# A change to a kernel

A Trainium2 kernel in Tile. Each change is traced through the code before it is run; then its result is given, and at the end why.

## The inputs

From the reference program:

~~~python
D_MODEL = 1024
BATCH = 1
SEQ = 512
DEPTH = 2
DEC_BATCH = 8
DEC_SEQ = 4
PAST_LEN = 4096
PAGE_SIZE = 128
N_AB = (DEPTH + 1) // 2
N_SSD = DEPTH // 2
ML_HEADS = 4
ML_DK = D_MODEL // 16
ML_DV = D_MODEL // 8
ML_QK = ML_HEADS * ML_DK
ML_V = ML_HEADS * ML_DV
GLA_HEADS = 4
GLA_DK = D_MODEL // 16
GLA_DV = D_MODEL // 8
GLA_QK = GLA_HEADS * GLA_DK
GLA_V = GLA_HEADS * GLA_DV
GLA_RANK = 16
GLA_TAU = 16.0
MIX_WIDTH = ML_V + GLA_V
AB_SPLITS = (ML_QK, ML_QK, ML_V, ML_V, ML_HEADS, ML_HEADS,
             GLA_QK, GLA_QK, GLA_V, GLA_V, GLA_RANK)
AB_IN = 2 * ML_QK + 2 * ML_V + 2 * ML_HEADS + 2 * GLA_QK + 2 * GLA_V + GLA_RANK
SSD_INNER = 2 * D_MODEL
SSD_HEADDIM = 64
SSD_HEADS = SSD_INNER // SSD_HEADDIM
SSD_STATE = 128
SSD_GROUPS = 4
SSD_HPG = SSD_HEADS // SSD_GROUPS
SSD_CONV = 4
SSD_CONV_DIM = SSD_INNER + 2 * SSD_GROUPS * SSD_STATE
SSD_IN = SSD_INNER + SSD_CONV_DIM + SSD_HEADS
D_FF = 4 * D_MODEL
CHUNK = 64
DN_ALPHA = (2 * DEPTH) ** 0.25
~~~

The reference program's inputs, by name, type and shape:

~~~text
x_prompt: float32 [1, 512, 1024]
x_sample: float32 [8, 4, 1024]
state_mlstm_C: float32 [1, 8, 4, 64, 128]
state_mlstm_n: float32 [1, 8, 4, 64]
state_mlstm_m: float32 [1, 8, 4]
state_gla_S: float32 [1, 8, 4, 64, 128]
state_ssd_h: float32 [1, 8, 32, 64, 128]
state_ssd_conv: float32 [1, 8, 3, 3072]
ab_w_in: float32 [1, 1024, 3096]
ab_ig_bias: float32 [1, 4]
ab_fg_bias: float32 [1, 4]
ab_ml_norm: float32 [1, 512]
ab_gla_wa2: float32 [1, 16, 256]
ab_gla_ba: float32 [1, 256]
ab_gla_norm: float32 [1, 512]
ab_w_out: float32 [1, 1024, 1024]
ssd_w_in: float32 [1, 1024, 5152]
ssd_conv_w: float32 [1, 4, 3072]
ssd_conv_b: float32 [1, 3072]
ssd_dt_bias: float32 [1, 32]
ssd_a_log: float32 [1, 32]
ssd_d: float32 [1, 32]
ssd_norm: float32 [1, 2048]
ssd_w_out: float32 [1, 2048, 1024]
mlp_w1: float32 [2, 1024, 4096]
mlp_w2: float32 [2, 4096, 1024]
ln_mix_g: float32 [2, 1024]
ln_mix_b: float32 [2, 1024]
ln_mlp_g: float32 [2, 1024]
ln_mlp_b: float32 [2, 1024]
~~~

## The kernel

This version passes the check below. Parts that the changes do not touch are left out, as marked.

~~~python
from contextlib import ExitStack, nullcontext
import numpy as np
import concourse.bass as bass
import concourse.tile as tile
from concourse import mybir
from concourse._compat import with_exitstack
F32 = mybir.dt.float32
F32R = mybir.dt.float32r
U32 = mybir.dt.uint32
AF = mybir.ActivationFunctionType
ALU = mybir.AluOpType
AX = mybir.AxisListType
PSUM = bass.MemoryType.PSUM
P = 128
D = 1024
KT = 8
NP = 512
NB, LS = 8, 4
NS = NB * LS
T = NP + NS
TH = T // 2
PB = NP - TH
HALVES = ((0, TH), (TH, T))
ALPHA = 4.0 ** 0.25
EPS = 1e-5
BIG = 1e38
# ... lines 27 to 33 stand in the diff
    one = [(b,) for b in range(8)]
    o = [("out", 0, 6, one[:4]), ("pair", 6), ("out", 0, 6, one[4:]), ("pair", 8),
         ("out", 6, 2, [(0, 1, 2, 3)]), ("pair", 10), ("out", 6, 2, [(4, 5, 6, 7)]), ("pair", 12)]
    for m in range(8, 24, 4):
        o += [("out", m, 4, two[:2]), ("pair", m + 6), ("out", m, 4, two[2:]), ("pair", m + 8)]
    return o[:-1] + [("pair", 28), ("pair", 30), ("last", 24, 8, one)]
MLP = _mlp_order()
def _consts():
# ... lines 42 to 55 left out
    i4 = np.zeros((P, 4)); i4[:4] = np.eye(4)
# ... lines 57 to 92 left out
class WeightStream:
    def __init__(self, tc, raw, hl, bufs):
        self.tc, self.nc, self.raw, self.hl, self.bufs = tc, tc.nc, raw, hl, bufs
        self.blocks, self.tiles, self.done, self.used = [], [], 0, 0
        self.extra, self.extra_phase, self.extra_bufs, self.turn = None, None, 0, 0
        self.pairs = None
        self.cut = [None, None]
# ... lines 100 to 106 left out
    def _emit(self, between=None):
# ... lines 108 to 116 left out
        with self.tc.high_priority(), ExitStack() as after:
# ... lines 118 to 121 left out
            w, hi, lo = (p.tile([P, KT, P], d, tag=n, name=n) for p, d, n in
# ... lines 123 to 144 left out
    def _pair(self, phase, src1, src2):
        nc = self.nc
        V = nc.vector
        r = []
        for src in (src1, src2):
            r.append(self.raw.tile([P, KT, P], F32, tag="wraw", name="wraw"))
# ... lines 151 to 158 left out
        for x in (r[0], sr[:, 0:2].rearrange("p s k c -> p (s k) c"), sr[:, 2:4].rearrange("p s k c -> p (s k) c"), a22):
# ... lines 160 to 162 left out
            hi = pool.tile([P, n, P], F32R, tag="whi" if n == KT else "w4h", name="whi", **kw)
            lo = pool.tile([P, n, P], F32R, tag="wlo" if n == KT else "w4l", name="wlo", **kw)
# ... lines 165 to 171 left out
    def next(self):
        look = self.bufs + (self.extra_bufs if self.extra_phase is not None else 0)
        while self.done < len(self.blocks):
            held = sum(self._size(b) for b in self.blocks[self.used:self.done])
            if held and held + self._size(self.blocks[self.done]) > look:
                break
            if sum(b[0] != self.extra_phase for b in self.blocks[self.used:self.done]) >= self.bufs:
                break
            self._emit()
        t = self.tiles[self.used]
        self.tiles[self.used] = None
        self.used += 1
        return t
@with_exitstack
def trunk_kernel(ctx, tc, a, stages=("ab", "mlp0", "ssd", "mlp1")):
    nc = tc.nc
    V, S, G, TE = nc.vector, nc.scalar, nc.gpsimd, nc.tensor
    cst = ctx.enter_context(tc.tile_pool(name="cst", bufs=1))
    raw = ctx.enter_context(tc.tile_pool(name="raw", bufs=3))
    hl = ctx.enter_context(tc.tile_pool(name="hl", bufs=HLB))
    psd = ctx.enter_context(tc.tile_pool(name="psd", bufs=3, space=PSUM))
    psm = ctx.enter_context(tc.tile_pool(name="psm", bufs=1, space=PSUM))
    def pm(name):
        turn[0] += 1
        k = spare[0] and turn[0] % 5 == 0
        return psm.tile([P, 512], F32, tag="k" if k else "m", name=name, bufs=1 if k else 4)
# ... lines 198 to 200 left out
    ws = WeightStream(tc, raw, hl, HLB)
    for st in stages:
# ... lines 203 to 223 left out
    xf = [None, None]
    xh = [cst.tile([P, KT, TH], F32R, name=f"xh{h}") for h in range(2)]
    xl = [cst.tile([P, KT, TH], F32R, name=f"xl{h}") for h in range(2)]
    ones = cst.tile([P, P], F32, name="ones")
    V.memset(ones, 1.0)
    epsc = cst.tile([P, 1], F32, name="epsc")
    V.memset(epsc, EPS)
    lnp = cst.tile([P, 64], F32, name="lnp")
    def split(hi, lo, src):
        S.copy(hi, src)
        V.tensor_tensor(lo, src, hi.bitcast(F32), ALU.subtract)
    def take_x(pool, bufs=12):
        loaded = [None]
        def part(h, k):
            t = pool.tile([P, 2, TH], F32, tag="ft", name="xin", bufs=bufs)
            loaded[0] = nc.sync.dma_start(out=t, in_=a["xT"][h, :, k:k + 2]).ins
            split(xh[h][:, k:k + 2], xl[h][:, k:k + 2], t)
        order = {mybir.EngineType.SP, mybir.EngineType.Activation, mybir.EngineType.DVE}
        with tc.high_priority(), tc.manual_schedule(engines=order):
            ws._emit([lambda k=k: part(0, k) for k in range(0, KT, 2)])
            ws.ahead(HEAD)
            for k in range(0, KT, 2):
                part(1, k)
        nc.sync.dma_start(out=lnp, in_=a["lnp"])
        return loaded[0]
    def new_xf(pool, src):
# ... lines 250 to 257 stand in the diff
        while not ready.issuperset(keys):
            yield 0
    def launch(gen, lane="norm"):
        lanes.setdefault(lane, []).append([next(gen), gen])
    def advance(q):
        q[0][0] = next(q[0][1], None)
        if q[0][0] is None:
            q.pop(0)
    def tick():
        for q in lanes.values():
# ... lines 268 to 272 left out
        while key not in ready:
# ... lines 274 to 276 left out
    def flush():
        while any(lanes.values()):
            for q in lanes.values():
                if q:
                    advance(q)
    def dense(w, rhs, kt, hf, evac, k0=0, ps=None):
        if ps is None:
            ps = psd.tile([P, 512], F32, tag="d", name="psd")
        n = kt * 3
        i = 0
        hi, lo = w
        for k in range(k0, k0 + kt):
            rh, rl = rhs(k, hf)
            for wt, rt in ((hi, rh), (hi, rl), (lo, rh)):
                tick()
                last[0] = TE.matmul(ps[:, :TH], wt[:, k, :], rt, start=i == 0, stop=i == n - 1).ins
                i += 1
        if evac is not None:
            with tc.high_priority():
                evac(hf, ps[:, :TH])
    def xrhs(k, hf):
        return xh[hf][:, k, :], xl[hf][:, k, :]
    def phase(ntile, rhs, kt, evac, head=0, tail=0, after=None):
        def group(ms):
            wt = [ws.next() for _ in ms]
            for hf in range(2):
                for m, w in zip(ms, wt):
                    dense(w, rhs, kt, hf, lambda h, p, m=m: evac(m, h, p))
                if after is not None and ms[-1] == ntile - 1:
                    after(hf)
        if head:
            group(list(range(head)))
        for m in range(head, ntile - tail):
# ... lines 310 to 368 stand in the diff
            for wt, bt in ((w[0], b[0]), (w[0], b[1]), (w[1], b[0])):
                tick()
                last[0] = TE.matmul(ps, wt[:, k], bt[:, k], start=first and n == 0, stop=n == 11, skip_group_check=not first).ins
                n += 1
    def mlp(l, phase_, outer, xp, out):
        own = outer.enter_context(ExitStack())
        pool = outer.enter_context(tc.tile_pool(name=phase_, bufs=1, reuse_waits="tile"))
        tp = own.enter_context(tc.tile_pool(name="t" + phase_, bufs=1, reuse_waits="tile"))
        ws.lend(own.enter_context(tc.tile_pool(name="hlt" + phase_, bufs=HLM, reuse_waits="tile")), phase_, HLM)
        ws.pairs = tp
# ... lines 379 to 381 left out
            tr = xp.tile([P, KT, TH], F32, tag="lnq", name="tsum", bufs=1)
# ... lines 383 to 403 left out
        def act(m, hf, x, r=None):
            c0, c1 = HALVES[hf]
# ... lines 406 to 440 left out
        def hrhs(m):
            def rhs(k, hf):
                c0, c1 = HALVES[hf]
                return hid[m + k][0][:, c0:c1], hid[m + k][1][:, c0:c1]
            return rhs
        phase(HEADM, xrhs, KT, act, head=HEADM)
        take_sums()
        for kind, m, *r in MLP:
            if kind == "pair":
                if m == 30:
                    ws.lend(None, None, 0)
                pair(m)
                continue
            n, blocks = r
# ... lines 455 to 462 stand in the diff
            todo = []
            for bs in blocks:
                w = ws.next()
                todo += zip(bs, w if len(bs) > 1 else [w])
                if whole and bs is not blocks[-1]:
                    continue
                for hf, (b, wb) in ([(h, x) for h in range(2) for x in todo] if whole else [(h, x) for x in todo for h in range(2)]):
                    dense(wb, hrhs(m), n, hf, lambda h, p, b=b: ev(b, h, p))
                todo = []
# ... lines 472 to 474 left out
    def ab(pool):
# ... lines 476 to 486 left out
        hstk, i4, hmask, seqm = C("hstk"), C("i4"), C("hmask"), C("seqm")
        selr = pool.tile([P, 4, P], F32R, name="selr", bufs=1)
        selt = pool.tile([P, 4, P], F32, tag="sc", name="selt", bufs=4)
# ... lines 490 to 508 left out
        def sc(name, shape=(P, NP)):
            return pool.tile(list(shape), F32, tag="sc", name=name, bufs=4)
        def small(name, shape, tag=None, bufs=1):
            return pool.tile(list(shape), F32, tag=tag or name, name=name, bufs=bufs)
# ... lines 513 to 520 left out
        gate = ft("gate")
        fm = {}
        vt = {}
        vraw = {}
        def tokmajor(key, h):
# ... lines 526 to 536 left out
            if h == 3:
# ... lines 538 to 540 left out
                st = pool.tile([P, 130], F32, tag="vstk", name="vstk", bufs=2)
# ... lines 542 to 545 left out
        def evac(m, hf, ps):
            key = order[m]
            c0, c1 = HALVES[hf]
# ... lines 549 to 572 left out
        order = [("gate", 0)] + [(k, i) for k, n in (("gq", 2), ("gk", 2), ("gv", 4), ("mq", 2), ("mk", 2),
                                                     ("mv", 4), ("gg", 4), ("mo", 4)) for i in range(n)]
        def head_out(mx, key, h, sT, enm=None):
# ... lines 576 to 628 left out
        def final_state(kdt, key, outs):
            for q in range(2):
# ... lines 631 to 635 left out
                st = pool.tile([P, 130], F32, tag="pst", name="pst", bufs=2)
# ... lines 637 to 640 left out
        def sample(key, q_, ksT, kstk, w, wl0, cols, den):
# ... lines 642 to 656 left out
            c0 = []
# ... lines 658 to 663 left out
            nv = num[:, :P].rearrange("p (h t) -> p h t", h=4)
# ... lines 665 to 703 left out
            mu = pm("smu")
            TE.matmul(mu[:, :P], ones, y, start=True, stop=True)
            V.scalar_tensor_tensor(y, mu[:, :P], -1.0 / 128, y, ALU.mult, ALU.add)
            sq = small("ssq", [P, P])
            S.activation(sq, y, AF.Square)
            yield W["s"]
            var = pm("svar")
# ... lines 711 to 726 left out
        gla = {}
        def gla_decay():
            gla["A"] = []
            for q in range(2):
                A = ft("A")
                t = ft("lat")
                for hf in range(2):
                    c0, c1 = HALVES[hf]
                    p = pm("la")
                    TE.matmul(p[:, :TH], wa2[:, q * P:(q + 1) * P], gate[:, c0:c1], start=True, stop=True)
                    S.activation(t[:, c0:c1], p[:, :TH], AF.Abs, bias=ba[:, q:q + 1])
                    V.tensor_scalar(A[:, c0:c1], p[:, :TH], ba[:, q:q + 1], 0.0, ALU.add, ALU.min)
                S.activation(t, t, AF.Exp, scale=-1.0)
                S.activation(t, t, AF.Ln, bias=1.0)
                V.tensor_tensor(t, A, t, ALU.subtract)
                V.tensor_tensor_scan(out=A, data0=C("rmask"), data1=t, initial=0.0, op0=ALU.mult, op1=ALU.add)
                gla["A"].append(A)
                yield W["dec"]
# ... lines 745 to 759 stand in the diff
            for q in range(2):
                sT = gla["sT"][q] = pool.tile([P, 10, 2, P], F32, tag="sT", name="sT", bufs=2)
                qm = pool.tile([P, 2, NP], F32, tag="z4", name="qm", bufs=2)
                for e in range(2):
                    S.activation(qm[:, e], Q[q][:, :NP], AF.Identity, scale=hm[:, e:e + 1])
                yield W["sc"]
                for e in range(2):
                    p = pm("gd")
                    for b in range(4):
                        TE.matmul(p[:, b * P:(b + 1) * P], K[q][:, b * P:(b + 1) * P], qm[:, e, b * P:(b + 1) * P],
# ... lines 770 to 772 left out
                for L in LEVELS[::-1] + (128, 256):
# ... lines 774 to 804 left out
                    else:
                        for i in range(2):
                            p = pm("gs")
                            TE.matmul(p, z[:, i * P:(i + 1) * P], zq.rearrange("p e t -> p (e t)"), start=True, stop=True)
                            S.copy(sT[:, 5 + 2 * i:7 + 2 * i], p.rearrange("p (e b t) -> p b e t", e=2, b=2))
                kd = sc("kd")
                S.activation(kd, A[q][:, :NP], AF.Exp, bias=gla_last(q), scale=-1.0 / 16)
                V.tensor_tensor(kd, kd, K[q][:, :NP], ALU.mult)
                yield W["kd"]
                p = pm("kdt")
                for b in range(4):
                    TE.transpose(p[:, b * P:(b + 1) * P], kd[:, b * P:(b + 1) * P], ident)
# ... lines 817 to 822 stand in the diff
                with hold():
                    for q in range(2):
                        As, Qs, Ks = A[q][:, NP:], Q[q][:, NP:], K[q][:, NP:]
                        if L:
                            F = small("sF", [P, NS])
                            Fv = F.rearrange("p (n u l) -> p n u l", u=2, l=L)
                            Asv = As.rearrange("p (n u l) -> p n u l", u=2, l=L)
                            V.tensor_tensor(F.rearrange("p (n c) -> p n c", c=2 * L), As.rearrange("p (n c) -> p n c", c=2 * L),
                                            Asv[:, :, 0, L - 1:L].broadcast_to([P, NS // (2 * L), 2 * L]), ALU.subtract)
                            S.activation(Fv[:, :, 1], Fv[:, :, 1], AF.Exp, scale=1.0 / 16)
                            S.activation(Fv[:, :, 0], Fv[:, :, 0], AF.Exp, scale=-1.0 / 16)
                            V.tensor_tensor(zq[:, q], F, Qs, ALU.mult)
                            for e in range(2):
                                V.scalar_tensor_tensor(z[:, q, 2 * q + e], Ks, hm[:, e:e + 1], F, ALU.mult, ALU.mult)
                        else:
# ... lines 838 to 844 stand in the diff
                if L:
# ... lines 846 to 868 stand in the diff
            wl0 = small("gwl0", [P, 2, NB], bufs=1)
            kz = small("gkz", [P, 2, 4, NS], bufs=1)
            G.memset(kz, 0.0)
            kstk = small("gkstk", [P, 2, P], bufs=1)
            for q in range(2):
                with hold():
                    As = A[q][:, NP:].rearrange("p (b t) -> p b t", t=LS)
                    last = As[:, :, LS - 1:LS]
                    S.activation(w[:, q], A[q][:, NP:], AF.Exp, scale=1.0 / 16)
                    S.activation(wl0[:, q, :, None], last, AF.Exp, scale=1.0 / 16)
                    d = small("gdl", [P, NB, LS])
# ... lines 880 to 889 left out
        ml = {}
        def ml_gates():
            rw = pool.tile([P, T], F32, name="rw", bufs=1)
# ... lines 893 to 898 left out
            with hold():
# ... lines 900 to 914 left out
                ms = small("ms", [4, NB])
                V.tensor_copy(ms, m[:, NP + LS - 1::LS])
                nc.sync.dma_start(out=a["s_m"], in_=ms)
                enm = uw[64:68]
                S.activation(enm, m, AF.Exp, scale=-1.0)
                ml["enm"] = enm
                wl = uw[32:36]
                V.tensor_scalar(wl[:, :NP], u[:, :NP], M[:, NP - 1:NP], None, ALU.subtract)
                Ms = M[:, NP:].rearrange("p (b t) -> p b t", t=LS)
                V.tensor_tensor(wl[:, NP:].rearrange("p (b t) -> p b t", t=LS), u[:, NP:].rearrange("p (b t) -> p b t", t=LS),
                                Ms[:, :, LS - 1:LS].broadcast_to([4, NB, LS]), ALU.subtract)
                S.activation(wl, wl, AF.Exp)
                nM = uw[96:100]
                V.tensor_scalar(nM, M, -1.0, None, ALU.mult)
                nMs = small("nMs", [4, NS])
                wi = small("wi", [4, NB, LS])
                V.tensor_tensor(wi, m0[:, :, None].broadcast_to([4, NB, LS]), Ms, ALU.subtract)
                S.activation(wi, wi, AF.Exp)
                wl0 = pool.tile([4, NB], F32, name="wl0", bufs=1)
# ... lines 934 to 939 stand in the diff
                TE.transpose(p[:, b_ * P:(b_ + 1) * P], uw[:, b_ * P:(b_ + 1) * P], ident)
# ... lines 941 to 956 stand in the diff
            sv = pool.tile([P, 256], F32, name="sv", bufs=1)
            V.tensor_copy(sv[:, :20], p[:, :20])
            V.tensor_copy(sv[:, 32:256], p[:, 32:256])
            ml["sv"] = sv
        def ml_head(h):
            q, e = h // 2, h % 2
            cols = ml["cols"]
            bc = row_bc(h)
            if e == 0:
                ml["E"] = pool.tile([P, 2, 10, P], F32, tag="sT", name="E", bufs=2)
            E = ml["E"][:, e]
# ... lines 968 to 976 left out
            K, Q = fm["mk", q], fm["mq", q]
# ... lines 978 to 1006 left out
        def ml_samples():
            sv = ml["sv"]
            K, Q = [fm["mk", i] for i in range(2)], [fm["mq", i] for i in range(2)]
# ... lines 1010 to 1018 left out
            E = small("sE", [P, NS])
# ... lines 1020 to 1023 left out
            for q in range(2):
                yield W["kd"]
# ... lines 1026 to 1028 left out
            w = sv[:, 64:128].rearrange("p (q t) -> p q t", q=2)
            wl0 = sv[:, 4:20].rearrange("p (q b) -> p q b", q=2)
            yield from sample("m", Q, E, kstk, w, wl0, None, sv[:, 128:256])
        def gla_lane():
            gla["cg"] = []
            yield from need(("gate", 0))
            yield W["dec"]
# ... lines 1036 to 1047 stand in the diff
        def ml_lane():
            ml["cg"] = []
            yield from need(("gate", 0))
            yield from ml_gates()
            yield from need("gla", ("mq", 1), ("mk", 1), "mvt")
            rows_bc(ml["nM"][:, :NP])
            ready.add("mscores")
            yield from pipeline([ml_head(h) for h in range(4)], W["mr"], (3, 0, 1, 2))
            ready.add("mheads")
            yield from ml_last()
# ... lines 1058 to 1063 stand in the diff
                dense(w, xrhs, KT, hf, lambda h, p, m=m: evac(m, h, p))
        for m, key in enumerate(order[:-4]):
            if m >= HEAD:
                w = ws.next()
                for hf in range(2):
                    dense(w, xrhs, KT, hf, lambda h, p, m=m: evac(m, h, p))
            if key[0] in ("gv", "mv"):
                launch(tokmajor(key[0][0], key[1]), "v")
        tails = [ws.next() for _ in range(4)]
        for hf in range(2):
# ... lines 1074 to 1092 left out
    def ssd(pool, ypool, dram, right, ahead, consts):
        conv = ExitStack()
        cpool = conv.enter_context(tc.tile_pool(name="conv", bufs=1, side="right", reuse_waits="tile"))
# ... lines 1096 to 1101 left out
        ng, dsk = ypool.tile([P, 16], F32, name="ng", bufs=1), prm[:, 136:152]
# ... lines 1103 to 1107 left out
        rows = pool.tile([P, T], F32, tag="E", name="rows", bufs=2)
# ... lines 1109 to 1112 left out
        dec = pool.tile([P, 32, 4], F32, name="dec", bufs=1)
# ... lines 1114 to 1122 left out
                t = pool.tile([P, 4, TQ], F32, tag="fm", name="dtq", bufs=4)
# ... lines 1124 to 1130 left out
        def dt_rows():
            v, e, s_, p_ = (sb[n] for n in "vesp")
# ... lines 1133 to 1153 left out
            s_, v = rows[96:128], dw
            V.tensor_scalar(v, dt, nA, -1.0, ALU.mult, ALU.mult)
            rm = pool.tile([32, T], F32, tag="fm", name="rm", bufs=4)
# ... lines 1157 to 1190 left out
        def ev_conv(m, out):
            st = {}
# ... lines 1193 to 1203 left out
            def post():
# ... lines 1205 to 1207 left out
                G.tensor_copy(cv0[:, m], cis[:, :, 4:7])
                n = NC - 3
                acc = cpool.tile([P, NC], F32, tag="acc", name="acc", bufs=2)
                S.activation(acc[:, :n], ci[:, :n], AF.Identity, scale=cw[:, m, 0:1], bias=cw[:, m, 4:5])
                for w in range(1, 4):
                    V.scalar_tensor_tensor(acc[:, :n], ci[:, w:w + n], cw[:, m, w:w + 1], acc[:, :n], ALU.mult, ALU.add)
                v4 = acc[:, NX:].rearrange("p (b t) -> p b t", t=7)[:, :, :LS]
                o4 = out[:, NP:].rearrange("p (b t) -> p b t", t=LS)
                S.activation(out[:, :NP], acc[:, :NP], AF.Tanh)
                S.activation(o4, v4, AF.Tanh)
# ... lines 1218 to 1224 stand in the diff
            heads = slice(8 * g, 8 * g + 8)
            yield W["sg"]
            yield from need("dt")
            Bt = pool.tile([P, 5, P], F32, tag="Bt", name="Bt", bufs=1)
            p = pm("Btp")
            for b in range(4):
                TE.transpose(p[:, b * P:(b + 1) * P], Bf[:, b * P:(b + 1) * P], ident)
            S.copy(Bt[:, 0:4], p.rearrange("p (b c) -> p b c", b=4))
# ... lines 1233 to 1236 left out
            def scores(b):
                n = P if b < 4 else NS
                tk = slice(b * P, b * P + n)
                if b < 4:
                    E = tls[b] = pool.tile([P, 8, P], F32, tag="E", name="E", bufs=2)
                else:
                    tls[b] = pool.tile([P, 8, NS], F32, tag="E4", name="E4", bufs=1)
                    E = tls[b][:NS]
# ... lines 1245 to 1279 left out
            def state(b):
                E, ec, z, xw = tls[b]
# ... lines 1282 to 1300 left out
            def outputs(b):
                E, ec, z, xw = tls.pop(b)
# ... lines 1303 to 1329 left out
            for o, s_, d in ((Bs, Bt[:NS, 4], 1), (Xs, xw[:NS], 2)):
                S.copy(o[0:32], s_)
                other, lo = (o[64:96], o[32:64]) if d == 1 else (o[32:64], o[64:96])
# ... lines 1333 to 1336 left out
        def samples(g, X, outputs, z, Bs, Xs):
# ... lines 1338 to 1365 left out
            V.tensor_tensor(z[64:].rearrange("p (h c) -> p h c", h=8), it[64:].rearrange("p (h c) -> p h c", h=8),
                            ecs[64:, heads, None].broadcast_to([64, 8, 64]), ALU.mult)
            yield W["so"]
            outputs(4)
            ready.add(("Y", g))
        def ev_z(g, j):
            def ev(hf, ps):
                c0, c1 = HALVES[hf]
                th = ypool.tile([P, TH], F32, tag="zt", name="zt", bufs=2)
                with tc.issue_after(tanh[0]) if g == 3 else nullcontext():
# ... lines 1376 to 1435 stand in the diff
            Y[g] = ypool.tile([P, 4, T], F32, tag="Y", name="Y", bufs=4)
            evs = [ev_conv(4 * g + j, Y[g][:, j]) for j in range(4)]
            if g == 0:
                evs = [(ev_dt, dt_rows)] + evs
                wt = ahead or [(ws.next(), None) for _ in range(HEAD)]
                for hf in range(2):
                    for (w, ps), (ev, post) in zip(wt, evs):
                        if hf == 0 and ps is not None:
                            with tc.high_priority():
                                ev(hf, ps[:, :TH])
# ... lines 1446 to 1456 left out
            Bf = pool.tile([P, T], F32, tag="fm", name="Bf", bufs=4)
            Cf = pool.tile([P, T], F32, tag="fm", name="Cf", bufs=4)
            for m, out in ((16 + g, Bf), (20 + g, Cf)):
                ev, post = ev_conv(m, out)
                one(ev)
                post()
            if g == 3:
                conv.close()
            launch(group(g, Bf, Cf), "ssd")
        hpool = right.enter_context(tc.tile_pool(name="ssdh", bufs=1, side="right", reuse_waits="tile"))
# ... lines 1467 to 1501 stand in the diff
    left = ctx.enter_context(ExitStack())
    while n < len(stages):
        st = stages[n]
        src = spill
        with ExitStack() as stk:
            if st == "ssd":
                right = stk.enter_context(ExitStack())
                ypool = right.enter_context(tc.tile_pool(name="ssdy", bufs=1, side="right", reuse_waits="tile"))
                dram = right.enter_context(tc.tile_pool(name="ssdd", bufs=1, space=bass.MemoryType.DRAM))
                if n == 0:
                    consts = ssd_consts(left.enter_context(tc.tile_pool(name="ssdc", bufs=1, reuse_waits="tile")))
                with tc.tile_pool(name="ssd", bufs=1, reuse_waits="tile") as pool:
                    if n == 0:
                        with tc.tile_pool(name="xin", bufs=1) as p2:
# ... lines 1516 to 1521 left out
            if st == "ab":
                with tc.tile_pool(name="ab", bufs=1, reuse_waits="tile") as pool, \
                        tc.manual_schedule(engines={mybir.EngineType.PE}):
                    ab(pool)
                if "ssd" in stages:
                    consts = ssd_consts(left.enter_context(tc.tile_pool(name="ssdc", bufs=1, reuse_waits="tile")))
            xp = stk.enter_context(tc.tile_pool(name=f"x{n}", bufs=1, side="right" if st == "ab" else "left", reuse_waits="tile"))
            new_xf(xp, src)
            order = stk.enter_context(ExitStack())
            order.enter_context(tc.manual_schedule(engines={mybir.EngineType.PE}))
            if st == "ab":
                with tc.tile_pool(name="hlxa", bufs=HLX, reuse_waits="tile") as hlx:
# ... lines 1534 to 1536 left out
            elif st == "ssd":
                with tc.tile_pool(name="ssdo", bufs=1, reuse_waits="tile") as pool, \
                        tc.tile_pool(name="hlxs", bufs=2, reuse_waits="tile") as hlx:
# ... lines 1540 to 1569 left out
def layout(i):
# ... lines 1571 to 1578 left out
    sp = dict(mq=(0, 256), mk=(256, 512), mv=(512, 1024), mo=(1024, 1536), mi=(1536, 1540), mf=(1540, 1544),
              gq=(1544, 1800), gk=(1800, 2056), gv=(2056, 2568), gg=(2568, 3080), ga=(3080, 3096))
# ... lines 1581 to 1609 left out
    tiles = [[*range(16 + 4 * g, 20 + 4 * g), 32 + g, 36 + g] for g in range(4)]
# ... lines 1611 to 1630 left out
    st = lambda v: v.transpose(2, 1, 0, 3).reshape(1, NB, 4, 64, P)
    return dict(y_prompt=y[:NP].reshape(1, NP, D), y_sample=y[NP:].reshape(NB, LS, D),
                p_C=r["p_C"].transpose(1, 0, 2).reshape(1, 1, 4, 64, P), p_n=r["p_n"].T.reshape(1, 1, 4, 64),
                p_m=r["p_m"].reshape(1, 1, 4), p_S=r["p_S"].transpose(1, 0, 2).reshape(1, 1, 4, 64, P),
                s_C=st(r["s_C"]), s_n=r["s_n"].transpose(2, 1, 0).reshape(1, NB, 4, 64),
                s_m=r["s_m"].T.reshape(1, NB, 4), s_S=st(r["s_S"]),
                p_h=r["p_h"].transpose(0, 2, 1).reshape(1, 1, 32, 64, P),
# ... lines 1638 to 1655 left out
~~~

## The check

Each version is built for the chip and then run in the instruction-level simulator with its race detector on. The run must end, and the outputs must be finite and agree with the reference within bounds. A version can fail by a data race, a semaphore race, a deadlock, NaN or inf, wrong values, a read of memory that it has not written, or a refusal by the build. The simulator fills memory that was never written with NaN and refuses most reads of bytes that still belong to an earlier tile. Tile gives a tile its slot at its first write; tiles of one tag take their slots in the order in which the code first writes them, while other ready work may be reordered; a deadlock over slots is found when the kernel is built. The race detector takes semaphore waits and drains, with what follows from them, as order. Queue order serves between TensorE's matmuls and transposes, except in the row-tile case below; on another engine it does not order a compute instruction's write after an earlier compute instruction's read, whatever the distance. It also counts as data races, when nothing orders them, two engines on one PSUM bank and 32-partition quadrant, reads included; two matmuls from different row tiles of one tiling mode into one bank and quadrant; and two Pool instructions in which different Q7 cores both read or both write the same 16 partitions, the cores being counted from each operand's start partition. A wait on an engine's compute instruction covers its earlier compute instructions. Most reads of SBUF or PSUM bytes last written under another tensor's name are refused, padding included.

## Change 1, to the kernel above

~~~diff
--- before.py
+++ after.py
@@ -27,7 +27,7 @@
 HLB, HLX, HLM = 5, 4, 1
 HEAD, TAIL = 5, 7
 HEADM = 6
-W = dict(dec=12, gates=120, sc=16, lev=14, v=8, kd=10, out=38, end=12, c0=20, u=13, s=16, ml=12, mr=40, dt=238, sg=72, sx=14, sq=26, so=48, l0=12, l1=12, v0=60, v1=55)
+W = dict(dec=12, gates=120, sc=16, lev=14, v=8, kd=10, out=38, ss=40, end=12, c0=20, u=13, s=16, ml=12, mr=40, dt=238, sg=72, sx=14, sq=26, so=48, l0=12, l1=12, v0=64, v1=55, f0=16, f1=18)
 LEVELS = (64, 32, 16, 8, 4, 2, 1)
 def _mlp_order():
     two = [(0, 1), (2, 3), (4, 5), (6, 7)]
@@ -250,8 +250,8 @@
         for h in range(2):
             xf[h] = pool.tile([P, KT, TH], F32, name=f"xf{h}", bufs=1)
             if src is not None:
-                for k in range(0, KT, 2):
-                    S.dma_start(out=xf[h][:, k:k + 2], in_=src[h][:, k:k + 2])
+                for k in range(0, KT, 4):
+                    S.dma_start(out=xf[h][:, k:k + 4], in_=src[h][:, k:k + 4])
     lanes, last = {}, [None]
     ready = set()
     def need(*keys):
@@ -310,59 +310,105 @@
             group([m])
         if tail:
             group(list(range(ntile - tail, ntile)))
-    def residual(first, ln=None, short=False):
+    def residual(first, ln=None, last_norm=None):
         def ev(m, hf, ps):
             x = xf[hf][:, m]
             if first:
-                V.scalar_tensor_tensor(x, x, ALPHA, ps, ALU.mult, ALU.add)
+                cut[0] = V.scalar_tensor_tensor(x, x, ALPHA, ps, ALU.mult, ALU.add).ins
             else:
                 V.tensor_tensor(x, x, ps, ALU.add)
             if ln is not None:
-                if m == 1:
+                E = G if hf and last_norm is None and m < KT - 1 else V
+                if hf and last_norm is not None and m >= KT // 2:
+                    ready.add(("last", m))
+                elif m == 1:
                     sums[hf] = ln.tile([P, TH], F32, tag="lns", name="lns", bufs=2)
-                    G.tensor_tensor(sums[hf], xf[hf][:, 0], x, ALU.add)
-                elif m > 1 and not (short and hf and m == KT - 1):
-                    (V if m == KT - 1 else G).tensor_tensor(sums[hf], sums[hf], x, ALU.add)
+                    E.tensor_tensor(sums[hf], xf[hf][:, 0], x, ALU.add)
+                elif m > 1:
+                    E.tensor_tensor(sums[hf], sums[hf], x, ALU.add)
+                if hf and last_norm is not None and m == KT // 2 - 1:
+                    launch(last_norm(), "last")
         return ev
-    sums = [None, None]
+    sums, cut = [None, None], [None]
     def layernorm(hf, i, pool, out=None):
         g, b = lnp[:, 16 * i:16 * i + 8], lnp[:, 16 * i + 8:16 * i + 16]
         n = TH
         x = xf[hf]
         yield W["l1" if hf else "l0"]
         mu = pm("mu")
-        short = out is not None and hf == 1
-        TE.matmul(mu[:, :n], ones, sums[hf], start=True, stop=not short)
-        if short:
-            TE.matmul(mu[:, :n], ones, x[:, KT - 1], start=False, stop=True)
+        TE.matmul(mu[:, :n], ones, sums[hf], start=True, stop=True)
         q = pool.tile([P, KT, n], F32, tag="lnq", name="lnq", bufs=1)
         for k in range(0, KT, 2):
             V.scalar_tensor_tensor(x[:, k:k + 2], mu[:, None, :n].broadcast_to([P, 2, n]), -1.0 / D, x[:, k:k + 2], ALU.mult, ALU.add)
             S.activation(q[:, k:k + 2], x[:, k:k + 2], AF.Square)
-        if not short:
-            G.tensor_tensor(q[:, 0:2], q[:, 0:2], q[:, 2:4], ALU.add)
-            V.tensor_tensor(q[:, 4:6], q[:, 4:6], q[:, 6:8], ALU.add)
-            V.tensor_tensor(q[:, 0:2], q[:, 0:2], q[:, 4:6], ALU.add)
-            V.tensor_tensor(q[:, 0], q[:, 0], q[:, 1], ALU.add)
-            yield W["v1" if hf else "v0"]
+        V.tensor_tensor(q[:, 0:2], q[:, 0:2], q[:, 2:4], ALU.add)
+        V.tensor_tensor(q[:, 4:6], q[:, 4:6], q[:, 6:8], ALU.add)
+        V.tensor_tensor(q[:, 0:2], q[:, 0:2], q[:, 4:6], ALU.add)
+        V.tensor_tensor(q[:, 0], q[:, 0], q[:, 1], ALU.add)
+        yield W["v1" if hf else "v0"]
         var = pm("var")
-        for k in range(KT if short else 1):
-            TE.matmul(var[:, :n], ones, q[:, k], start=k == 0, stop=k == KT - 1 or not short)
+        TE.matmul(var[:, :n], ones, q[:, 0], start=True, stop=True)
         rs = pool.tile([P, n], F32, tag="lnr", name="lnr", bufs=2)
         S.activation(rs, var[:, :n], AF.Ln, bias=epsc, scale=1.0 / D)
         S.activation(rs, rs, AF.Exp, scale=-0.5)
+        if out is not None:
+            normed(x, g, b, rs, out[hf])
+            return
+        for k in range(0, KT, 2):
+            r = slice(k, k + 2)
+            V.tensor_tensor(x[:, r], x[:, r], rs[:, None].broadcast_to([P, 2, n]), ALU.mult)
+            for j in (k, k + 1):
+                S.activation(x[:, j], x[:, j], AF.Identity, scale=g[:, j:j + 1], bias=b[:, j:j + 1])
+            split(xh[hf][:, r], xl[hf][:, r], x[:, r])
+    def normed(x, g, b, rs, out):
         for k in range(KT):
-            xk, gk, bk = x[:, k], g[:, k:k + 1], b[:, k:k + 1]
-            V.scalar_tensor_tensor(xk, xk, gk, rs, ALU.mult, ALU.mult)
-            if out is not None:
-                S.activation(xk, xk, AF.Identity, bias=bk)
-                if k % 2 or k == KT - 2:
-                    k0 = k if k >= KT - 2 else k - 1
-                    nc.sync.dma_start(out=out[hf][:, k0:k + 1], in_=x[:, k0:k + 1])
-                continue
-            S.activation(xh[hf][:, k], xk, AF.Identity, bias=bk)
-            V.scalar_tensor_tensor(xl[hf][:, k], xk, bk, xh[hf][:, k].bitcast(F32), ALU.add, ALU.subtract)
-            S.activation(xk, xk, AF.Identity, bias=bk)
+            xk = x[:, k]
+            V.scalar_tensor_tensor(xk, xk, g[:, k:k + 1], rs, ALU.mult, ALU.mult)
+            S.activation(xk, xk, AF.Identity, bias=b[:, k:k + 1])
+            if k % 2 or k == KT - 2:
+                k0 = k if k >= KT - 2 else k - 1
+                nc.sync.dma_start(out=out[:, k0:k + 1], in_=x[:, k0:k + 1])
+    def last_layernorm(i, pool, out):
+        g, b = lnp[:, 16 * i:16 * i + 8], lnp[:, 16 * i + 8:16 * i + 16]
+        n, x, h = TH, xf[1], KT // 2
+        def less(mu, k, f):
+            V.scalar_tensor_tensor(x[:, k:k + 2], mu[:, None, :n].broadcast_to([P, 2, n]), f, x[:, k:k + 2], ALU.mult, ALU.add)
+        yield W["f0"]
+        mu = pm("mu")
+        TE.matmul(mu[:, :n], ones, sums[1], start=True, stop=True)
+        q = pool.tile([P, KT, n], F32, tag="lnq", name="lnq", bufs=1)
+        for k in (4, 6, 0, 2):
+            less(mu, k, -1.0 / (h * P))
+            if k < h:
+                S.activation(q[:, k:k + 2], x[:, k:k + 2], AF.Square)
+        V.tensor_tensor(q[:, 0:2], q[:, 0:2], q[:, 2:4], ALU.add)
+        V.tensor_tensor(q[:, 0], q[:, 0], q[:, 1], ALU.add)
+        s = pool.tile([P, n], F32, tag="lns", name="lns", bufs=2)
+        for k in range(h, KT - 1):
+            yield from need(("last", k))
+            S.activation(q[:, k], x[:, k], AF.Square)
+            if k > h:
+                V.tensor_tensor(s, x[:, k], x[:, k - 1] if k == h + 1 else s, ALU.add)
+            V.tensor_tensor(q[:, 0], q[:, 0], q[:, k], ALU.add)
+        yield W["f1"]
+        mu, var = pm("mu"), pm("var")
+        TE.matmul(mu[:, :n], ones, s, start=True, stop=False)
+        TE.matmul(var[:, :n], ones, q[:, 0], start=True, stop=False)
+        k = KT - 1
+        yield from need(("last", k))
+        TE.matmul(mu[:, :n], ones, x[:, k], start=False, stop=True)
+        S.activation(q[:, k], x[:, k], AF.Square)
+        TE.matmul(var[:, :n], ones, q[:, k], start=False, stop=True)
+        ms, v = q[:, 1], q[:, 2]
+        with tc.high_priority():
+            S.activation(ms, mu[:, :n], AF.Square, scale=1.0 / D)
+            V.scalar_tensor_tensor(v, var[:, :n], 1.0 / D, ms, ALU.mult, ALU.subtract)
+        rs = pool.tile([P, n], F32, tag="lnr", name="lnr", bufs=2)
+        S.activation(rs, v, AF.Ln, bias=epsc)
+        S.activation(rs, rs, AF.Exp, scale=-0.5)
+        for k in range(0, KT, 2):
+            less(mu, k, -1.0 / D)
+        normed(x, g, b, rs, out[1])
     def quarter(w, b, ps, first):
         n = 0
         for k in range(4):
@@ -455,8 +501,9 @@
             if kind == "last":
                 own.close()
                 ws.lend(outer.enter_context(tc.tile_pool(name="hlx" + phase_, bufs=HLX, reuse_waits="tile")), phase_, HLX)
-                phase(8, hrhs(m), n, residual(False, xp, out is not None), tail=TAIL,
-                      after=lambda hf: launch(layernorm(hf, 2 * l + 1, xp, out)))
+                end = None if out is None else lambda: last_layernorm(2 * l + 1, xp, out)
+                phase(8, hrhs(m), n, residual(False, xp, end), tail=TAIL,
+                      after=lambda hf: launch(layernorm(hf, 2 * l + 1, xp, out)) if end is None or hf == 0 else None)
                 continue
             ev = residual(m == 0)
             whole = (m, blocks[0][0]) == (0, 0)
@@ -745,15 +792,13 @@
         def gla_scores():
             gla["sT"] = {}
             gla["kst"] = []
-            sst = small("sst", [P, NS], bufs=1)
-            gla["sst"] = sst
             A, Q, K = gla["A"], [fm["gq", i] for i in range(2)], [fm["gk", i] for i in range(2)]
             zk = []
             for j in range(2):
                 z = pool.tile([P, NP], F32, name=f"zk{j}", bufs=1)
                 G.memset(z, 0.0)
                 zk.append(z)
-            skz = [pool.tile([P, 2, 4, NS], F32, name=f"skz{j}", bufs=1) for j in range(2)]
+            skz = gla["skz"] = [pool.tile([P, 2, 4, NS], F32, name=f"skz{j}", bufs=1) for j in range(2)]
             for j in range(2):
                 G.memset(skz[j], 0.0)
             n = 0
@@ -817,6 +862,26 @@
                 kt = pool.tile([P, 4, P], F32, tag="kdt", name="kdt", bufs=2)
                 S.copy(kt, p.rearrange("p (b c) -> p b c", b=4))
                 gla["kst"].append(kt)
+        def hold():
+            st = ExitStack()
+            for x in gla["last"]:
+                st.enter_context(tc.issue_after(x))
+            return st
+        def gla_last(q):
+            t = small("alast", [P, 1])
+            V.tensor_scalar(t, gla["A"][q][:, NP - 1:NP], 1.0 / 16, None, ALU.mult)
+            return t
+        def pipeline(gens, gap, order):
+            gens, t = list(gens), 0
+            while t < len(gens) + len(order) - 1:
+                for k in order:
+                    if 0 <= t - k < len(gens):
+                        next(gens[t - k])
+                yield gap
+                t += 1
+        def gla_sample_scores():
+            sst = gla["sst"] = small("sst", [P, NS], bufs=1)
+            A, Q, K, skz = gla["A"], [fm["gq", i] for i in range(2)], [fm["gk", i] for i in range(2)], gla["skz"]
             for L, mk in ((0, "seye"), (1, "sl1"), (2, "sl2")):
                 z = skz[L % 2]
                 zq = small("szq", [P, 2, NS])
@@ -838,7 +903,7 @@
                             V.tensor_copy(zq[:, q], Qs)
                             for e in range(2):
                                 V.tensor_scalar(z[:, q, 2 * q + e], Ks, hm[:, e:e + 1], None, ALU.mult)
-                yield W["kd"]
+                yield W["ss"]
                 p = pm("ss")
                 for q in range(2):
                     TE.matmul(p[:, :NS], z[:, q].rearrange("p h t -> p (h t)"), zq[:, q], start=q == 0, stop=q == 1)
@@ -846,23 +911,7 @@
                     V.copy_predicated(sst, C(mk).bitcast(U32), p[:, :NS])
                 else:
                     V.tensor_tensor(sst, p[:, :NS], C(mk), ALU.mult)
-        def hold():
-            st = ExitStack()
-            for x in gla["last"]:
-                st.enter_context(tc.issue_after(x))
-            return st
-        def gla_last(q):
-            t = small("alast", [P, 1])
-            V.tensor_scalar(t, gla["A"][q][:, NP - 1:NP], 1.0 / 16, None, ALU.mult)
-            return t
-        def pipeline(gens, gap, order):
-            gens, t = list(gens), 0
-            while t < len(gens) + len(order) - 1:
-                for k in order:
-                    if 0 <= t - k < len(gens):
-                        next(gens[t - k])
-                yield gap
-                t += 1
+            ready.add("sscores")
         def gla_samples():
             A, K = gla["A"], [fm["gk", i] for i in range(2)]
             w = small("gw", [P, 2, NS], bufs=1)
@@ -934,6 +983,11 @@
                 V.tensor_copy(wl0, wi[:, :, LS - 1])
                 V.tensor_copy(nMs, nM[:, NP:])
                 ml["nM"] = nM
+                bd = rw[96:100, :384].rearrange("p (j h t) -> p j h t", j=3, h=4)
+                wls = small("wls", [4, NS])
+                V.tensor_copy(wls, wl[:, NP:])
+                for j, r in enumerate((u[:, NP:], wls, enm[:, NP:])):
+                    V.tensor_tensor(bd[:, j], r[:, None, :].broadcast_to([4, 4, NS]), i4[0:4, :, None].broadcast_to([4, 4, NS]), ALU.mult)
             yield W["gates"]
             p = pm("uwt")
             for b_ in range(4):
@@ -941,16 +995,11 @@
             cols = pool.tile([P, 4, 68], F32, name="cols", bufs=1)
             V.tensor_copy(cols, p.rearrange("p (b c) -> p b c", b=4)[:, :, :68])
             ml["cols"] = cols
-            bd = sc("bd")[0:4, :384].rearrange("p (j h t) -> p j h t", j=3, h=4)
-            wls = small("wls", [4, NS])
-            V.tensor_copy(wls, wl[:, NP:])
-            for j, r in enumerate((u[:, NP:], wls, enm[:, NP:])):
-                V.tensor_tensor(bd[:, j], r[:, None, :].broadcast_to([4, 4, NS]), i4[0:4, :, None].broadcast_to([4, 4, NS]), ALU.mult)
             p = pm("sc")
             for j in range(2):
-                TE.matmul(p[:, 2 * j:2 * j + 2], bd[:, j].rearrange("p h t -> p (h t)"), ones[0:4, 0:2], start=True, stop=True)
+                TE.matmul(p[:, 2 * j:2 * j + 2], bd[:, j].rearrange("p h t -> p (h t)"), ones[96:100, 0:2], start=True, stop=True)
             TE.matmul(p[:, 32:64], hstk[0:4], nMs, start=True, stop=True)
-            TE.matmul(p[:, 128:256], ones[0:4], bd[:, 2].rearrange("p h t -> p (h t)"), start=True, stop=True)
+            TE.matmul(p[:, 128:256], ones[96:100], bd[:, 2].rearrange("p h t -> p (h t)"), start=True, stop=True)
             for q in range(2):
                 TE.matmul(p[:, 64 + 32 * q:96 + 32 * q], hfeat[0:4, q], wi.rearrange("p b t -> p (b t)"), start=True, stop=True)
                 TE.matmul(p[:, 4 + 8 * q:12 + 8 * q], hfeat[0:4, q], wl0, start=True, stop=True)
@@ -1036,12 +1085,14 @@
             yield from gla_decay()
             yield from need(("gq", 1), ("gk", 1))
             yield from gla_scores()
+            launch(gla_sample_scores(), "ss")
             ready.add("gscores")
             yield from need("gvt")
             yield from pipeline([head_out(gla, "g", h, gla["sT"][h // 2][:, :, h % 2]) for h in range(4)], W["out"], (1, 0))
             ready.add("gla")
             yield W["end"]
             final_state(gla["kst"], "g", a["p_S"])
+            yield from need("sscores")
             yield from gla_samples()
             yield from need("mscores")
             yield from ml_samples()
@@ -1058,6 +1109,7 @@
             ready.add("ml")
         launch(gla_lane(), "gla")
         launch(ml_lane(), "ml")
+        lanes.setdefault("ss", [])
         heads = [ws.next() for _ in range(HEAD)]
         for hf in range(2):
             for m, w in enumerate(heads):
@@ -1218,7 +1270,7 @@
                 V.scalar_tensor_tensor(out[:, :NP], out[:, :NP], 1.0, acc[:, :NP], ALU.add, ALU.mult)
                 V.scalar_tensor_tensor(o4, o4, 1.0, v4, ALU.add, ALU.mult)
             return ev, post
-        Y, sqs, tanh = [None] * 4, {}, [None]
+        Y, sqs, gates, tanh = [None] * 4, {}, {}, [None]
         lanes.setdefault("smp", [])
         def group(g, Bf, Cf):
             X = Y[g]
@@ -1376,60 +1428,65 @@
                     t = S.activation(th, ps, AF.Tanh, scale=0.5).ins
                 if g == 2 or (j, hf) == (3, 1):
                     tanh[0] = t
-                V.scalar_tensor_tensor(th, th, 1.0, ps, ALU.add, ALU.mult)
+                cut[0] = V.scalar_tensor_tensor(th, th, 1.0, ps, ALU.add, ALU.mult).ins
                 y = Y[g][:, j, c0:c1]
                 G.tensor_tensor(y, y, th, ALU.mult)
+                gates[g, j, hf] = th
             return ev
-        def squares(g):
-            for hf, (c0, c1) in enumerate(HALVES):
-                sq = sqs[g, hf] = ypool.tile([P, TH], F32, name=f"sq{g}{hf}", bufs=1)
+        def square(g, j, hf):
+            if (j, hf) == (0, 0) and g % 2 == 0:
+                sqs[g] = ypool.tile([P, 4, TH], F32, name=f"sq{g}", bufs=1)
+                sqs[g + 1] = sqs[g][:, 2:]
+                sqs[g] = sqs[g][:, :2], sqs[g]
+            t = gates.pop((g, j, hf))
+            c0, c1 = HALVES[hf]
+            sq = sq_of(g, hf)
+            if j == 0:
                 S.activation(sq, Y[g][:, 0, c0:c1], AF.Square)
-                for j in range(1, 4):
-                    t = ypool.tile([P, TH], F32, tag="zt", name="sqj", bufs=2)
-                    S.activation(t, Y[g][:, j, c0:c1], AF.Square)
-                    G.tensor_tensor(sq, sq, t, ALU.add)
-        def norms(gs):
-            ps = {}
-            for g in gs:
-                for hf in range(2):
-                    ps[g, hf] = pm("nv")
-                    TE.matmul(ps[g, hf][:, :TH], ones, sqs[g, hf], start=True, stop=True)
+            else:
+                S.activation(t, Y[g][:, j, c0:c1], AF.Square)
+                V.tensor_tensor(sq, sq, t, ALU.add)
+        def sq_of(g, hf):
+            return (sqs[g] if g % 2 else sqs[g][0])[:, hf]
+        def sums_of(g):
+            for hf in range(2):
+                p = pm("nv")
+                TE.matmul(p[:, :TH], ones, sq_of(g, hf), start=True, stop=True)
+                S.copy(sq_of(g, hf), p[:, :TH])
+        def norms(g):
             with tc.issue_after(tanh[0]):
                 S.preload_act_table_set("natural_log_exp_and_others")
-                for k, p in ps.items():
-                    S.activation(sqs[k], p[:, :TH], AF.Ln, bias=epsc, scale=1.0 / (4 * 512))
-                    tanh[0] = S.activation(sqs[k], sqs[k], AF.Exp, scale=-0.5).ins
-        def scale(g):
-            for hf, (c0, c1) in enumerate(HALVES):
-                for j in range(4):
-                    y = Y[g][:, j, c0:c1]
-                    V.scalar_tensor_tensor(y, y, ng[:, 4 * g + j:4 * g + j + 1], sqs[g, hf], ALU.mult, ALU.mult)
-        def parts(g, hi, lo):
-            for hf, (c0, c1) in enumerate(HALVES):
-                for j in range(4):
-                    y, h = Y[g][:, j, c0:c1], hi(j, hf)
-                    if g or lo is None:
-                        S.copy(h, y)
-                    if lo is not None:
-                        V.tensor_tensor(lo(j, hf), y, h.bitcast(F32), ALU.subtract)
+                s = sqs[g][1]
+                S.activation(s, s, AF.Ln, bias=epsc, scale=1.0 / (4 * 512))
+                tanh[0] = S.activation(s, s, AF.Exp, scale=-0.5).ins
+        def scaled(g, j, hf, hi, lo):
+            c0, c1 = HALVES[hf]
+            y = Y[g][:, j, c0:c1]
+            V.scalar_tensor_tensor(y, y, ng[:, 4 * g + j:4 * g + j + 1], sq_of(g, hf), ALU.mult, ALU.mult)
+            split(hi, lo, y)
         def one(ev):
             w = ws.next()
             for hf in range(2):
                 dense(w, xrhs, KT, hf, ev)
         def done(g):
             until(("Y", g))
-        def gate(g):
+        def gate(g, beside=()):
             if g < 3:
                 done(g)
-                for j in range(4):
-                    one(ev_z(g, j))
+                order, wt = [(j, hf) for j in range(4) for hf in range(2)], {}
             else:
-                flush()
-                wt = [ws.next() for _ in range(4)]
-                for hf in range(2):
-                    for j, w in enumerate(wt):
-                        dense(w, xrhs, KT, hf, ev_z(g, j))
-            squares(g)
+                order, wt = [(j, hf) for hf in range(2) for j in range(4)], {j: ws.next() for j in range(4)}
+            for i, (j, hf) in enumerate(order):
+                if j not in wt:
+                    wt[j] = ws.next()
+                dense(wt[j], xrhs, KT, hf, ev_z(g, j))
+                if i:
+                    square(g, *order[i - 1])
+                if i == 3 and g:
+                    sums_of(g - 1)
+                if i < len(beside):
+                    beside[i]()
+            square(g, *order[-1])
         for g in range(4):
             if g == 3:
                 gate(0)
@@ -1467,35 +1524,37 @@
         yh0 = hpool.tile([P, 4, T], F32R, name="yh0", bufs=1)
         nc.sync.dma_start(out=a["p_conv"], in_=ncp)
         nc.sync.dma_start(out=a["s_conv"], in_=cv0)
-        for g in range(1, 4):
+        for g in range(1, 3):
             gate(g)
-            if g == 2:
-                norms((0, 1))
-                scale(0)
-                parts(0, lambda j, hf: yh0[:, j, slice(*HALVES[hf])], None)
-                scale(1)
-        return Y, yh0, scale, parts, norms
-    def ssd_out(Y, yh0, scale, parts, norms, pool, xp, ypool):
+        norms(0)
+        flush()
+        return yh0, Y, gate, sums_of, norms, scaled
+    def ssd_out(yh0, Y, gate, sums_of, norms, scaled, pool, xp, ypool):
         yl0 = xp.tile([P, KT, TH], F32R, tag="lnq", name="yl0", bufs=1).rearrange("p k t -> p (k t)").rearrange("p (j t) -> p j t", j=4)
-        yh, yl = [yh0, pool.tile([P, 4, T], F32R, name="yh1", bufs=1)], [yl0]
-        for g in range(2):
-            if g == 1:
-                yl.append(ypool.tile([P, 4, T], F32R, tag="Y", name="yl1", bufs=4))
-            parts(g, lambda j, hf: yh[g][:, j, slice(*HALVES[hf])], lambda j, hf: yl[g][:, j, slice(*HALVES[hf])])
+        yh, yl = [yh0, pool.tile([P, 4, T], F32R, name="yh1", bufs=1)], [yl0, pool.tile([P, 4, T], F32R, name="yl1", bufs=1)]
+        def part(g, j, hf):
+            s_, k = slice(*HALVES[hf]), 4 * g - 8 + j
+            with tc.issue_after(cut[0]):
+                scaled(g, j, hf, *((xh[hf][:, k], xl[hf][:, k]) if g >= 2 else (yh[g][:, j, s_], yl[g][:, j, s_])))
+        gate(3, [lambda g=g, j=j: part(g, j, 0) for g in range(2) for j in range(4)])
         def rhs(k, hf):
             s_ = slice(*HALVES[hf])
             return yh[k // 4][:, k % 4, s_], yl[k // 4][:, k % 4, s_]
-        res = residual(True)
+        res, todo = residual(True), [(g, j, hf) for hf in range(2) for g in (2, 3) for j in range(4)]
         for ms in ([0, 1, 2, 3], [4], [5], [6], [7]):
             wt = [ws.next() for _ in ms]
             for hf in range(2):
                 for m, w in zip(ms, wt):
                     dense(w, rhs, KT, hf, lambda h, p: res(m, h, p))
+                    if ms[0] == hf == 0 and m < 4:
+                        for j in range(2):
+                            part(m // 2, 2 * (m % 2) + j, 1)
+                    if m >= 4:
+                        for _ in range(2):
+                            part(*todo.pop(0))
             if ms[0] == 0:
-                norms((2, 3))
-                for g in (2, 3):
-                    scale(g)
-                    parts(g, lambda j, hf: xh[hf][:, 4 * g - 8 + j], lambda j, hf: xl[hf][:, 4 * g - 8 + j])
+                sums_of(3)
+                norms(2)
         phase(8, xrhs, KT, residual(False, xp), tail=TAIL, after=lambda hf: launch(layernorm(hf, 2, xp)))
     n = 0
     spill, ahead = a["xT"], None
~~~

### Trace

**1. Hunks.**
- a. `W`: new waits `ss`, `f0`, `f1`; `v0` 64.
- b. `new_xf`: DMAs of 4 k-slices instead of 2.
- c. `residual`, `layernorm`, new `normed`, `last_layernorm`: tags `lns`, `lnq`, `lnr`, PSUM `pm`, lane "last", `cut`.
- d. `mlp` "last": passes `end`; `layernorm` only for hf 0 when `out` is set.
- e. `gla_scores`: the sample part becomes `gla_sample_scores`; helpers move; wait `ss`; key "sscores".
- f. `ml_gates`: `bd` moves from `sc("bd")[0:4]` to `rw[96:100, :384]`, built inside `hold()`; three matmuls use `ones[96:100]`; PSUM tile `p = pm("sc")`.
- g. `gla_lane`: launches lane "ss", waits on "sscores"; `lanes.setdefault("ss", [])`.
- h. ssd: `gates`, `square`, `sums_of`, `norms`, `scaled`, `gate`; tag `zt`, tiles `sq0`, `sq2`.
- i. `ssd_out`: `gate(3)` moves here; `yl1` moves to `pool`; `part` writes `xh`/`xl`.

**2. Hunk b.** k = 0, 4 cover slices 0:4 and 4:8, all of `KT`. Closed.

**3. Hunk c, `layernorm`.** New order: x·rs, then `Identity` with `scale=g`, `bias=b`, then `split`. That gives x·rs·g + b, as before. `sums[hf]` collects m = 0..7 when `last_norm is None` or hf = 0, so one matmul gives the full mean. `E` is GpSimd only on SBUF tiles.

**4. `last_layernorm`, algebra.** `sums[1]` holds k = 0..3, 512 features, so the factor -1/(4·128) gives a shift c. `less` subtracts c from all eight slices. Slices 4..7 may not have their residual yet, but with `first` False the update is `x + ps`, which commutes with the shift. Squares of k = 4..6 wait on `need(("last", k))`. Σ(x−c) over 0..3 is zero, so `mu` from slices 4..7 alone, divided by D, is the remaining mean. `s` runs k=5: x5+x4, k=6: x6+s, and x7 enters by matmul. v = var/D − ms is the variance. `q[:, 1]` and `q[:, 2]` are dead once folded into `q[:, 0]`.

**5. Can a slice get the residual before the shift and be squared unshifted?** The generator executes `less` for (4, 6, 0, 2) before any `need`, so every square follows the shift in trace order. `mu` and `var` are two live PSUM tiles, and two live tiles never share a bank, so their interleaved groups keep their written-bits. `launch(last_norm(), "last")` can add a key to `lanes` from `evac`. `dense` calls `evac` after its `tick()` loop, so `lanes` is not being iterated. The launch inside `gla_lane` is covered by `setdefault("ss", [])`.

**6. Slots there.** With TAIL = 7: m=0 runs alone, then hf 0 runs m=1..7, launches `layernorm(0)`, and hf 1 runs m=1..7, 24 ticks each. `lnq` has one buffer. `layernorm(0)` takes it after l0 = 12 ticks and folds it into `q[:, 0]`; its `var` matmul comes 64 ticks later, near tick 76. `last_norm` launches after m=3, tick 72, and resumes after f0 = 16, near tick 88. So the last PE read of the old `q` precedes the new `mu` matmul. `s` is the third `lns` tile and reuses the slot of `sums[0]`, read at tick 12. `tick` is partly left out, so these counts are approximate.

**7. Hunks e, g.** `sst` is written at L=0 in full before the predicated copies. `gla_samples` waits for "sscores". `skz` is memset in `gla_scores` before the launch. `hold` reads `gla["last"]`, whose writer is left out.

**8. Hunk f, operands.** `bd[:, j]` starts at partition 96 of `rw` ([P, T], 384 ≤ 544 columns). Its inputs are unchanged. Each matmul needs `lhsT` and `rhs` on the same start partition, which `ones[96:100]` gives. Whether `rw[96:100]` holds other live data is in lines left out; `nM` is `uw[96:100]`, a differently named view.

**9. Hunk f, the PSUM tile.** All eight matmuls write one tile, `p = pm("sc")`, [P, 512] fp32, 2 KiB per partition, one bank. The Trainium skill, TensorE: Matmul & The Clock Gate, states that the row position of a tile is the start partition of `lhsT`/`rhs`. In issue order:
- j=0, 1: `bd[:, j]`, `ones[96:100, 0:2]`, K=4, M=128, row tile 96, columns 0:2 and 2:4.
- `hstk[0:4]`, `nMs`: K=4, row tile 0, columns 32:64.
- `ones[96:100]`, `bd[:, 2]`: K=4, M=128, row tile 96, columns 128:256.
- q=0, 1: `hfeat[0:4, q]` with `wi`, `wl0`: row tile 0, columns 64:128 and 4:20.

Every output is `p[:, ...]`, all four quadrants. Before the change every operand started at partition 0, a single row tile.

**10. Does anything order row tile 96 against row tile 0?** All have K=4 and 128 output partitions, so the tiling mode is the same. The Trainium skill, PSUM — Partial Sum Buffer, states that different row tiles may not access one bank at the same time, that software must synchronise them, and that disjoint columns still collide. Tile gives two TensorE instructions queue order only. The check does not accept queue order across row tiles. The `hstk` matmul waits on the VectorE copy `nMs`, and later ones on `wi`, `wl0`, `bd`. All these are written inside `hold()` before `yield W["gates"]` and none depends on a matmul into `p`. No `yield`, drain or read of `p` stands between the matmuls; the first reader, `V.tensor_copy(sv[:, :20], ...)`, follows all eight. The pairs 96→0, 0→96 and 96→0 are unordered on the same bank and quadrants. This is a bank conflict on every schedule.

**11. Hunk h, `zt` with two buffers.** Trip i writes `th_i`, then `square(order[i-1])` overwrites and releases `th_{i-1}`. At trip i+1 the slot of `th_{i-1}` is free. The closing `square(g, *order[-1])` releases the last. For j=0 the tile is released by the GpSimd multiply alone.

**12. `sqs`.** `sq0` holds g=0 in slices 0:2 and g=1 in 2:4. `sums_of(0)` runs in `gate(1)`, `sums_of(1)` in `gate(2)`, then `norms(0)` reads all four slices written. `sums_of(2)` runs in `gate(3)`, `sums_of(3)` precedes `norms(2)`. The scale 1/(4·512) is unchanged.

**13. Hunk i.** `gate(3)` has 8 trips and 8 `beside` calls for hf 0 of g=0, 1. The hf 1 parts run after m=0..3 of hf 0: (0,0..1), (0,2..3), (1,0..1), (1,2..3), before the first hf 1 `dense`. `todo` has 16 entries; m=4..7 × 2 halves × 2 pops = 16. They overwrite `xh`/`xl` after `gate(3)`'s last read. `flush()` now precedes the return, so `Y[3]` is complete. `yl1` adds 4·544·4 = 8704 bytes to `ssdo` while `gate(3)` holds four weight tiles; the pool totals and the lending lines are left out, so no sum can be formed.

**14. Forecast.** The arithmetic and slot changes close. A build refusal over space (step 13) or a slot deadlock (step 6) is possible but not shown. The row-tile conflict of step 10 is certain and lies in the first stage, `ab`. The run is expected to stop there with a data race on the `pm("sc")` bank.

Verdict before the run: it fails with a data race (chance of passing: 14 in 100).

### Result

The version failed with a data race.

~~~text
PsumBankConflict: PSUM bank conflict (core 0): PE WRITE(sc_1627) and the earlier PE WRITE(sc_1627) both use PSUM bank 4, partitions 0-31, and nothing orders them: the earlier instruction is PE instruction #862 and engine PE is only synchronized with PE instructions through #835. PSUM collision: two Tensor Engine matmuls from different row tiles (stationary operands at SBUF partitions 96 and 0, tiling mode 32x128) write the same PSUM bank quadrant (partitions 0-127 and 0-127) without ordering. The PE array runs different row tiles of one tiling mode concurrently; on trn2 this is NRT error 1004 (PSUM_COLLISION) at 4 or more fp32 columns per matmul and silently wrong sums at 1-2 columns.
Prior Instruction I-1629 :  PE Matmult out=[dt.float32@sc_1627_set+2:[[512, 128], [1, 2]]] in=[dt.float32@ones_77_set+12288:[[128, 4], [1, 2]], dt.float32@rw_364_set+52352:[[544, 4], [1, 128]]] start_tensor_calc=True stop_tensor_calc=True tile_size=(32, 128) tile_position=(96, 0) 
Current Instruction I-1630 :  PE Matmult out=[dt.float32@sc_1627_set+32:[[512, 128], [1, 32]]] in=[dt.float32@nMs_1292_set:[[32, 4], [1, 32]], dt.float32@con_162_set+834:[[1650, 4], [1, 128]]] start_tensor_calc=True stop_tensor_calc=True tile_size=(32, 128) tile_position=(0, 0) 
~~~

## Trying a fix

Step 10 found it: I-1629 (stationary `bd[:, j]` in `rw`, row tile 96) and I-1630 (`hstk[0:4]`, row tile 0) both write `sc_1627`, bank 4, unordered. Each row tile needs its own PSUM tile, which leaves `bd` in `rw[96:100]`.

~~~diff
--- before.py
+++ after.py
@@ -999,12 +999,15 @@
             for j in range(2):
                 TE.matmul(p[:, 2 * j:2 * j + 2], bd[:, j].rearrange("p h t -> p (h t)"), ones[96:100, 0:2], start=True, stop=True)
+            TE.matmul(p[:, 128:256], ones[96:100], bd[:, 2].rearrange("p h t -> p (h t)"), start=True, stop=True)
+            sv = pool.tile([P, 256], F32, name="sv", bufs=1)
+            V.tensor_copy(sv[:, :4], p[:, :4])
+            V.tensor_copy(sv[:, 128:256], p[:, 128:256])
+            p = psm.tile([P, 512], F32, tag="m", name="sc0", bufs=4)
             TE.matmul(p[:, 32:64], hstk[0:4], nMs, start=True, stop=True)
-            TE.matmul(p[:, 128:256], ones[96:100], bd[:, 2].rearrange("p h t -> p (h t)"), start=True, stop=True)
             for q in range(2):
                 TE.matmul(p[:, 64 + 32 * q:96 + 32 * q], hfeat[0:4, q], wi.rearrange("p b t -> p (b t)"), start=True, stop=True)
                 TE.matmul(p[:, 4 + 8 * q:12 + 8 * q], hfeat[0:4, q], wl0, start=True, stop=True)
-            sv = pool.tile([P, 256], F32, name="sv", bufs=1)
-            V.tensor_copy(sv[:, :20], p[:, :20])
-            V.tensor_copy(sv[:, 32:256], p[:, 32:256])
+            V.tensor_copy(sv[:, 4:20], p[:, 4:20])
+            V.tensor_copy(sv[:, 32:128], p[:, 32:128])
             ml["sv"] = sv
         def ml_head(h):
~~~

Row tile 96 now writes only the `sc` tile and row tile 0 only `sc0`; a slot passes on only after its VectorE reader. The copies fill the same columns 0:20 and 32:256 of `sv`. `sc0` takes one more turn of tag "m" without advancing `turn`. The first tile is copied out before it, so a slot deadlock is unlikely. Space with `yl1` in `pool`, slots in `last_layernorm` and the left-out lines around `rw` stay open; passing is somewhat more likely than not. Chance of passing: 69 in 100.

The patched version passed the check.

The run confirms that one PSUM tile per row tile cures the fault, with no added order between the row tiles; it was not run on a chip. "Each row tile needs its own PSUM tile" is too strong: a wait between the row tiles, or one common row tile, would also serve. The whole change is kept. The price is one more PSUM tile, of tag "m", and two more VectorE copies. The printed lines show no other place to mend.

## Why change 1 failed

The rule is in the message and in the Trainium skill, PSUM — Partial Sum Buffer, which agree: matmuls from different row tiles of one tiling mode may not write one bank and quadrant unless software orders them. Before the change, `sc("bd")[0:4]` and `ones[0:4]` kept every matmul in row tile 0, so queue order served.

A chip would be harmed (not run): the skill reports error 1004 at 4 or more columns and wrong sums at 1-2. The reported pair mixes 2 and 32 columns, but the later 128-column `ones[96:100]` matmul and its 32-column neighbours are all above 4.

The trace in hindsight. Steps 9 and 10 decided it, and they hold: they listed the eight matmuls by row tile and found no wait between tiles 96 and 0. The first pair listed is the one reported.

Steps 6 (`tick`), 7 (`gla["last"]`), 8 (`rw`) and 13 (space) rested on left-out lines. The failing version was built, so the slot deadlock of step 6 and the space refusal of step 13 did not occur; the patched version keeps those lines and was built too, with one more tile of tag "m". It also keeps `bd` in `rw[96:100]` and gave right values, so the check found no live data overwritten there. The trace named no second fault, and none showed.

To carry over. When a change moves the start partition of a small-K matmul operand to another 32-partition group, list the row tile of every matmul that writes the same PSUM tile. Different row tiles of one tiling mode into one bank and quadrant need a wait or an explicit drain between them, separate PSUM tiles, or operands moved to one common row tile.
